# A change to a kernel

A Trainium2 kernel in raw Bass. Each change is traced through the code before it is run; then its result is given, and at the end why.

## The inputs

From the reference program:

~~~python
D_MODEL = 1024
BATCH = 1
SEQ = 512
DEPTH = 1
CHUNK = 64
EPS = 1e-6
GMLP_BLOCK = 128
GMLP_GROUPS = 4
GMLP_GROUP_DIM = 128
GMLP_WIDTH = GMLP_GROUPS * GMLP_GROUP_DIM
HG_HEADS = 8
HG_DK = 128
HG_DV = D_MODEL // HG_HEADS
HG_WIDTH = HG_HEADS * HG_DK
HG_VWIDTH = HG_HEADS * HG_DV
N_BRANCH = 2
D_FF = 4 * D_MODEL
IN_SPLITS = (GMLP_WIDTH, GMLP_WIDTH, HG_WIDTH, HG_WIDTH, HG_VWIDTH, HG_VWIDTH, D_MODEL, D_MODEL)
IN_COLS = sum(IN_SPLITS)
DEPTH_2 = 2
N_EVEN = (DEPTH_2 + 1) // 2
N_ODD = DEPTH_2 // 2
D_FF_2 = 2816
N_MOD = 9
ATT_HEADS = 4
ATT_QK_DIM = 64
ATT_V_DIM = 2 * ATT_QK_DIM
QK_COLS = ATT_HEADS * 2 * ATT_QK_DIM
ATT_WIDTH = ATT_HEADS * ATT_V_DIM
Q_BLOCK = 128
POOL_WINDOWS = (2, 4, 8, 16)
POOL_GROUPS = len(POOL_WINDOWS)
POOL_WIDTH = D_MODEL // 2
POOL_GROUP_DIM = POOL_WIDTH // POOL_GROUPS
AB_IN_WIDTH = 2 * QK_COLS + ATT_WIDTH + POOL_WIDTH
MIX_WIDTH = ATT_WIDTH + POOL_WIDTH
CONV_WIDTH = D_MODEL
CONV_K = 3
_drawn_inputs = setup_inputs
def setup_inputs(seed=0):
    out = dict(first_inputs(seed))
    for name, value in second_inputs(seed + 1).items():
        if name != "x":
            out[name + "_2"] = value
    return out
def setup_inputs(seed=0):
    import zlib
    import numpy as np
    out = dict(_drawn_inputs(seed))
    spreads = {}
    factors = {'gmlp_ln_g': 2.988,
     'gmlp_ln_b': 7.623,
     'hg_norm_g': 2.676,
     'qk_norm_g_2': 8.0,
     'lambda_q1_2': 64.0,
     'lambda_k1_2': 200.0,
     'lambda_q2_2': 4.299,
     'lambda_k2_2': 2.82,
     'subln_g_2': 2.913}
    for name, (base, spread) in spreads.items():
        noise = np.random.default_rng([zlib.crc32(name.encode()), seed]).standard_normal(out[name].shape)
        drawn = base * np.exp(spread * noise) if base else spread * noise
        out[name] = __import__('jax').numpy.asarray(drawn.astype(out[name].dtype))
    for name, factor in factors.items():
        out[name] = (out[name] * factor).astype(out[name].dtype)
    return out
~~~

## The kernel

This version passes the check below. Parts that the changes do not touch are left out, as marked.

~~~python
from contextlib import ExitStack
import concourse.bass as bass
from concourse import mybir
F32 = mybir.dt.float32
F32R = mybir.dt.float32r
I32 = mybir.dt.int32
U8 = mybir.dt.uint8
ALU = mybir.AluOpType
ACT = mybir.ActivationFunctionType
AX = mybir.AxisListType
ds = bass.ds
P = 128
EPS = 1e-6
class Steps:
    def __init__(self, sem, names, reps=1, base=0):
        self.sem, self.names, self.base, self.per = sem, list(names), base, len(names)
        assert len(set(self.names)) == self.per
        self.end = base + reps * self.per
        self.place = {n: k for k, n in enumerate(self.names)}
        self.cursor = 0
    def one(self, name):
        assert self.names[self.cursor % self.per] == name, (name, self.names[self.cursor % self.per])
        self.cursor += 1
        return 1
    def after(self, name, i=0):
        k = self.base + self.place[name] + 1
        return k + i * self.per if isinstance(i, int) else i * self.per + k
    def before(self, i=0):
        return self.base + i * self.per if isinstance(i, int) else i * self.per + self.base
def at(reg, stride, const):
    return reg * stride + const
# ... lines 32 to 37 left out
):
    _, S, D = x.shape
# ... lines 40 to 44 left out
    FF = w_ff1.shape[2]
    FFG = FF // D
    FF2 = ffn_wg_2.shape[3]
    PAIRS = D // PAN
    QUADS = DK // 2
    HALVES = [64, 32, 16, 8, 4, 2, 1]
    LV = len(HALVES)
    LAST = LV - 1
    MODS = w_ada_2.shape[2] // P
    AQ = w_ada_2.shape[2] // FFG
    AC = AQ // P
    LAM_INIT = 0.8 - 0.6 * 1.0
    WIN = (2, 4, 8, 16)
    ZU, ZV = 0, GW
    ZQ, ZF, ZI, ZO, GA, GB = (2 * GW + k * D for k in range(6))
    U_HG = 0
    U_GM = U_HG + 4 * PAIRS
    U_MIX = U_GM + 4
    U_OUT = U_MIX + 4 * PAIRS
    U_FF = U_OUT + 4
    u = U_FF + 8 * FFG
    GROUPS = []
    left = FF2 // P
    while left:
        GROUPS.append(min(8, left))
        left -= GROUPS[-1]
    U_FFN = {}
    U_AB = U_ABO = U_C = U_CO = 0
    for l in range(2):
        for j in range(2):
            if j == 1:
                if l == 0:
                    U_AB, U_ABO, u = u, u + 8, u + 12
                else:
                    U_C, U_CO, u = u, u + 12, u + 16
            for g, n in enumerate(GROUPS):
                U_FFN[l, j, g] = u
                u += n + 4
    U_END = u
    assert U_END % 2 == 0
    SEVEN = [(0, 0), (0, 1), (1, 0), (1, 1)]
    PLAIN_PAIRS = 2
    def seven_from(l, j, g):
        if (l, j, g) == (0, 0, 0):
            return GROUPS[g] // 2
# ... lines 90 to 96 stand in the diff
        return next(u for u, done in enumerate(ADA) if done > o)
    MOD_UNIT = [ada_unit(DK * q + DK + 1) + 1 for q in range(2 * FFG - 1)]
    SEVEN_FIRST = {}
    n_seven = 0
    for l, j in SEVEN:
        for g, n in enumerate(GROUPS):
            SEVEN_FIRST[l, j, g] = n_seven - seven_from(l, j, g)
            n_seven += n // 2 - seven_from(l, j, g)
    ctx = ExitStack()
    with ctx:
        cursor = [(nc.sbuf_usable_end - nc.sbuf_bytes_remaining + 31) // 32 * 32]
        def sb(name, shape, dt, offset=None):
            size = {F32: 4, F32R: 4, I32: 4, U8: 1}[dt]
            for n in shape[1:]:
                size *= n
            if offset is None:
                offset = cursor[0]
                cursor[0] = (offset + size + 31) // 32 * 32
            return nc.alloc_sbuf_tensor_at(name, shape, dt, offset=offset)
        def sem(name):
            return ctx.enter_context(nc.semaphore(name))
        xT = sb("xT", [P, DK, S], F32)
        w_raw = sb("w_raw", [P, 2, UNIT], F32)
        w_hi = sb("w_hi", [P, 2, UNIT], F32R)
        w_lo = sb("w_lo", [P, 2, UNIT], F32R)
        a_hi = sb("a_hi", [P, DK, S], F32R)
        a_lo = sb("a_lo", [P, DK, S], F32R)
        KB = 1024
        arena = cursor[0]
        cursor[0] += 82 * KB
        sq = sb("sq", [P, 2, S], F32)
        stats = sb("stats", [P, 2, S], F32)
        ssq, rstd = stats[:, 0, :], stats[:, 1, :]
        nt_place = cursor[0]
        nt = sb("nt", [P, 2, S], F32)
        ev = sb("ev", [P, 2, 2 * S], F32)
        hid = sb("hid", [P, 2 * S], F32)
        ones = sb("ones", [P, P], F32)
        half_ones = sb("half_ones", [P, P], F32)
        ident = sb("ident", [P, P], F32)
        causal = sb("causal", [P, P], F32)
# ... lines 138 to 160 left out
        b_hi = ar("b_hi", [P, DK, S], F32R, 48)
# ... lines 162 to 229 left out
        row_pairs = [nt[:, :, :]] + [b.rearrange("p (two n) -> p two n", two=2) for b in (ev[:, 0, :], ev[:, 1, :], hid[:, :])]
# ... lines 231 to 266 left out
        out_taken = [sem("out_taken0"), sem("out_taken1")]
# ... lines 268 to 286 left out
        s_f_act, s_f_dve, s_ada = sem("ff_act"), sem("ff_dve"), sem("ada_dve")
# ... lines 288 to 306 left out
        rows = [nt[:, 0, :], nt[:, 1, :], ev[:, 0, 0:S], ev[:, 0, S:2 * S], ev[:, 1, 0:S], ev[:, 1, S:2 * S],
                hid[:, 0:S], hid[:, S:2 * S]]
# ... lines 309 to 313 left out
        for name in NORMS:
            if name == "mix":
# ... lines 316 to 318 left out
                norm_act[name] = Steps(s_n_act, names, base=ba)
                ba = norm_act[name].end
                names = [f"t{k}{half}" for half in "ab" for k in range(DK)] + [f"lo{k}" for k in range(DK)]
                norm_dve[name] = Steps(s_n_dve, names, base=bd)
                bd = norm_dve[name].end
                norm_pe[name] = Steps(s_n_pe, ["suma", "sumb"], base=bp)
                bp = norm_pe[name].end
                continue
            names = [f"sq{k}" for k in range(DK - 1)] + ["sq7a", "lna", "rstda", "hi0a", "hi1a", "sq7b"]
            names += ["hi2a", "hi3a", "lnb", "hi4a", "hi5a", "rstdb", "hi6a", "hi7a"]
            names += [f"hi{k}b" for k in range(DK)]
            names += ["plain_ln", "plain_rstd"] if name == "00" else []
            norm_act[name] = Steps(s_n_act, names, base=ba)
            ba = norm_act[name].end
            names = [f"add{k}" for k in range(DK - 1)] + ["add6b"] + [f"t{k}{half}" for half in "ab" for k in range(DK)]
            names += [f"lo{k}" for k in range(DK)]
            norm_dve[name] = Steps(s_n_dve, names, base=bd)
            bd = norm_dve[name].end
            norm_pe[name] = Steps(s_n_pe, ["suma", "sumb"] + (["plain_sum"] if name == "00" else []), base=bp)
            bp = norm_pe[name].end
        fin_dve = Steps(s_fin_dve, ["sqg", "sqe", "sum7"] + [f"p{k}" for k in range(DK)]
                        + [f"x{k}" for k in range(DK)])
        fr_act = Steps(s_r_act, ["e", "l", "eq", "lq", "rq", "k", "qc", "E0"], reps=PAIRS, base=1)
        fr_dve = Steps(s_r_dve, ["a", "lf", "t"] + [f"cum{j}" for j in range(2 * NT)]
                       + ["T12", "st", "Dr0", "Dl0"], reps=PAIRS)
        hg_act = Steps(s_h_act, ["E1", "eo", "E2", "E3", "lo", "E4", "ro", "E5", "E6", "qz"]
                       + [f"x{h}{j}{i}" for h in range(2) for j in range(NT - 1) for i in range(j + 1, NT)]
                       + ["ekd", "sc0", "sc1", "sqo", "sqh", "lno", "rso", "yh"], reps=PAIRS)
        lv_names = []
        for v in range(LV):
            if v + 1 < LV:
                lv_names += [f"Dr{v + 1}"] + ([f"Dl{v + 1}"] if v + 1 < LAST else [])
            lv_names += [f"Q{v}"] + ([f"K{v}"] if v < LAST else []) + ([f"cp{v - 1}"] if v else [])
            lv_names += ["so"] if v == LV - 2 else []
        hg_dve = Steps(s_h_dve, lv_names + ["kd0", "kd1", f"cp{LV}", f"cp{LAST}", "QQ0", "QQ1", "QQ2", "KD", "sql", "y1", "y2", "yl"],
                       reps=PAIRS, base=1)
        hg_pe = Steps(s_h_pe, [f"s{v}" for v in range(LV)] + ["x0", "x1", "o", "ss"], reps=PAIRS)
        gm_act = Steps(s_g_act, ["gv0", "gu0", "gu1", "ln", "rs", "ws"] + [f"d{g}" for g in range(4)])
        gm_dve = Steps(s_g_dve, [f"bn{t}" for t in range(NT)] + [f"ag{t}" for t in range(NT)]
                       + [f"{n}{t}" for t in range(NT) for n in ("n", "g", "b")] + ["wz", "mb0", "mu0"]
                       + [f"{n}{g + (n != 'dl')}" for g in range(3) for n in ("mb", "mu", "dl")] + ["dl3"])
# ... lines 360 to 367 stand in the diff
        mod_dve = Steps(s_mod, ["mod"], reps=2 * FFG)
        mods = Steps(s_mods, [f"{n}0{j}" for j in range(3) for n in ("gain", "gate")] + ["sub8", "pair"]
                     + [f"{n}1{j}" for j in range(3) for n in ("gain", "gate")])
        ffn_act, ffn_dve = {}, {}
        ba, bd = 0, 1
        for l in range(2):
            for j in range(2):
                for g, n in enumerate(GROUPS):
                    ffn_act[l, j, g] = Steps(s_w_act, ["hi"], reps=n // 2, base=ba)
                    ffn_dve[l, j, g] = Steps(s_w_dve, ["lo"], reps=n // 2, base=bd)
                    ba, bd = ffn_act[l, j, g].end, ffn_dve[l, j, g].end
        x_act = [Steps(s_x_act[b], ["hi"], reps=n_seven) for b in range(5)]
        x_dve = [Steps(s_x_dve[b], ["lo"], reps=n_seven) for b in range(5)]
        x_sum = Steps(s_x_sum, [f"s{m}{c}" for c in "gu" for m in (3, 2, 4, 1)], reps=n_seven)
        y_act = Steps(s_y_act, ["u1g", "u1u", "u2g", "u2u", "u3g", "u3u", "silu21", "silu22", "silu1"], reps=n_seven)
        y_dve = Steps(s_y_dve, ["c11g", "c11u", "c22g", "c22u", "c12g", "mul21", "mul22", "c12u", "mul1"], reps=n_seven)
        y_pe = Steps(s_y_pe, ["p1g", "p2g", "p1u", "p2u", "p6g", "p6u", "p7g", "p7u", "p4g", "p4u"], reps=n_seven)
        t_dve = Steps(s_t_dve, ["step", "r1", "r3", "r2", "r4", "lo2", "lo3", "lo4", "lo1"], reps=len(SEVEN))
        token_dve = Steps(s_b_dve, ["b12", "b11", "b22", "b21"])
        t_act = Steps(s_t_act, ["hi2", "hi3", "hi4", "hi1"], reps=len(SEVEN))
        TILES = [(h, i) for h in range(3) for i in range(NT)] + [(3, i) for i in reversed(range(NT))]
        def score_bank(n):
            return 2 if n > PAIRED and n % 2 else 0
        N_T = len(TILES)
        tile = [f"{h}{i}" for h, i in TILES]
        FILL = [(3, 2), (3, 2), (3, 3), (3, 2), (3, 2), (3, 3), (3, 2), (3, 2), (3, 3),
                (1, 1), (1, 1), (1, 1), (1, 1), (1, 1), (1, 0), (1, 0)]
        PAIRED = 10
        names_a = ["ir", "cr", "hr", "lam", "or", "sq0", "hq0", "ln0", "rs0", "sq1", "hq1", "ln1", "rs1", "e000", "e100"]
        names_d = ["inv", "qs", "l0", "l1", "l2", "l3", "hl0", "hl1", "mx00"]
        names_p = ["n0", "n1", "s00"]
        for k in range(8):
            h, i = TILES[k]
            if i == 0 and h:
                names_a += [f"sqo{h - 1}", f"oq{h - 1}", "hq2"]
            names_a += [f"wt{tile[k]}"] + ([f"lno{h - 1}"] if i == 0 and h else [])
            names_a += [f"e0{tile[k + 1]}", f"e1{tile[k + 1]}"]
            names_p += [f"s{tile[k + 1]}"]
            if i == 0 and h:
                names_p += [f"ss{h - 1}"]
                names_a += [f"rso{h - 1}"]
# ... lines 409 to 440 left out
        cv_act = Steps(s_c_act, ["hi"], reps=PAIRS)
# ... lines 442 to 455 left out
        x_unit = {"ffn": U_OUT, "00": U_FF + 8 * FFG - 4,
# ... lines 457 to 459 left out
        def taken(eng, un, banks=2):
# ... lines 461 to 466 left out
        def _(sp):
# ... lines 468 to 484 left out
            with sp.Fori(1, PAIRS) as i:
                for k, o in enumerate((ZF, ZQ, ZO, ZI)):
                    load(k % 2, at(i, 8, 2 * (U_HG + k) - 2), win[:, :, ds(i * PAN + o, PAN)])
# ... lines 488 to 490 left out
            with sp.Fori(1, PAIRS + 1) as i:
                for k, (w, o) in enumerate(((win, GB), (wub, 0), (win, GA), (wua, 0))):
                    load(k % 2, at(i, 8, 2 * (U_MIX + k - 4) - 2), w[:, :, ds(i * PAN + (o - PAN), PAN)])
            def square(w, u0, n=4):
                v = view(w)
                with sp.Fori(0, n // 2) as i:
                    for k in range(2):
                        load(k, at(i, 4, 2 * (u0 + k) - 2), v[:, :, ds(i * 2 * PAN + k * PAN, PAN)])
# ... lines 499 to 501 left out
            with sp.Fori(0, FFG) as g:
                for k in range(4):
                    load(k % 2, at(g, 16, 2 * (U_FF + k) - 2), wf1[:, :, ds(g * D + k * PAN, PAN)])
                for k in range(4):
                    load(k % 2, at(g, 16, 2 * (U_FF + 4 + k) - 2),
                         wf2[ds(g, 1), :, :, k * PAN:(k + 1) * PAN].rearrange("g p k n -> p (g k) n"))
            def ffn(l, j):
                vg, vu = view(ffn_wg_2[l, j]), view(ffn_wu_2[l, j])
                r0 = 0
                for g, n in enumerate(GROUPS):
                    u0 = U_FFN[l, j, g]
                    with sp.Fori(0, n // 2) as i:
                        load(0, at(i, 4, 2 * u0 - 2), vg[:, :, ds(i * PAN + r0, PAN)])
                        load(1, at(i, 4, 2 * u0), vu[:, :, ds(i * PAN + r0, PAN)])
# ... lines 516 to 537 left out
            with sp.Fori(1, PAIRS // 2 + 1) as i:
                for m in range(6):
                    o = (D, 2 * D, 0)[m % 3] + (m // 3) * PAN
                    load(m % 2, at(i, 12, 2 * (U_C + m - 6) - 2), wc[:, :, ds(i * 2 * PAN + (o - 2 * PAN), PAN)])
# ... lines 542 to 553 left out
        def _(pool):
# ... lines 555 to 559 left out
            pool.affine_select(out=ident[:, :], in_=ident[:, :], compare_op=ALU.not_equal, fill=1.0, base=0,
                               pattern=[[-1, P]], channel_multiplier=1).then_inc(consts_ready, 1)
            pool.affine_select(out=causal[:, :], in_=causal[:, :], compare_op=ALU.is_ge, fill=-1e30, base=0,
# ... lines 563 to 567 left out
            pool.iota(xor_i[:, :], pattern=[[0, P]], base=0, channel_multiplier=1).then_inc(consts_ready, 1)
            pool.iota(col_i[:, :], pattern=[[1, P]], base=0, channel_multiplier=0).then_inc(consts_ready, 1)
            pool.iota(dif_i[:, :], pattern=[[1, P]], base=0, channel_multiplier=-1).then_inc(consts_ready, 1)
# ... lines 571 to 579 left out
            for o in range(2 * FFG * DK):
                l, g, k = o // (FFG * DK), o // DK % FFG, o % DK
# ... lines 582 to 590 left out
            for g, w in enumerate(WIN):
                src = pu[:, g, :]
                sh = 1
                for m in range(w.bit_length() - 1):
                    dst = hid[:, (m % 2) * S:(m % 2 + 1) * S]
# ... lines 596 to 612 left out
        def _(pe):
            def product(slot, un, kc, hi, lo, wait_k=None, ks=None, between=None):
                pe.wait_ge(lo_done, at(un, 2, 1))
                pe.wait_ge(out_taken[slot], at(un, 1, 2 - slot))
# ... lines 617 to 621 left out
                for k, b in order:
# ... lines 623 to 626 left out
                    if k >= DK // 2 and not half_seen:
                        half_seen = True
                        pe.wait_ge(lo_done, at(un, 2, 2))
# ... lines 630 to 637 left out
            def product_tokens(slot, un, wait_k=None, between=None):
                pe.wait_ge(lo_done, at(un, 2, 1))
                pe.wait_ge(out_taken[slot], at(un, 1, 2 - slot))
                o = po[:, slot, :, :].rearrange("p b (t n) -> p (b t) n", n=PAN)
                for t in range(NT):
                    if between is not None and t == NT // 2:
                        between()
                    for k in range(DK):
                        if wait_k is not None and t == 0:
                            wait_k(k)
                        if t == 0 and k == DK // 2:
                            pe.wait_ge(lo_done, at(un, 2, 2))
# ... lines 650 to 769 left out
            def sixteenth(slot, un, tokens, j):
                if j == 0:
                    pe.wait_ge(lo_done, at(un, 2, 2))
                    pe.wait_ge(out_taken[slot], at(un, 1, 2 - slot))
# ... lines 774 to 882 left out
            def down(u0, kc, wait_k, then=None):
                if then is None:
                    with pe.Fori(0, 2) as i:
                        for v in range(2):
                            product(v, i * 2 + u0 + v, kc, b_hi, b_lo, wait_k if v == 0 else None)
                    return
                for v in range(3):
                    product(v % 2, u0 + v, kc, b_hi, b_lo, wait_k if v == 0 else None)
                product_tail(1, u0 + 3, kc, b_hi, b_lo, then)
# ... lines 892 to 901 left out
            def hidden_group(g, first=False, last=False):
                u0 = g * 8 + U_FF
# ... lines 904 to 908 left out
                for v in range(3 if last else 4):
                    product(v % 2, u0 + 4 + v, DK, b_hi, b_lo,
                            (lambda k: pe.wait_ge(s_f_dve, ff_dve.after(f"lo{k // 2}", g))) if v == 0 else None)
                    modulate(ADA_FF + 8 * g + 4 + v)
                if last:
                    product_tail(1, u0 + 7, DK, b_hi, b_lo, "00")
            for g in range(FFG):
                hidden_group(g, first=g == 0, last=g == FFG - 1)
# ... lines 917 to 921 left out
            def last_down(u0, kc, wait_k):
# ... lines 923 to 928 left out
                product(0, u0, kc, b_hi, b_lo, wait_k)
                product(1, u0 + 1, kc, b_hi, b_lo)
                turned(0)
                product(0, u0 + 2, kc, b_hi, b_lo)
# ... lines 933 to 936 left out
                for b, cols_ in ((0, slice(0, S)), (1, H[0]), (1, H[1])):
# ... lines 938 to 942 left out
                    for k in range(kc):
                        wh = w_hi[:, 1, k * PAN + b * P:k * PAN + (b + 1) * P]
                        wl = w_lo[:, 1, k * PAN + b * P:k * PAN + (b + 1) * P]
                        pe.matmul(o, wh, b_hi[:, k, cols_], start=(k == 0), stop=False)
                        pe.matmul(o, wh, b_lo[:, k, cols_], start=False, stop=False)
                        mm = pe.matmul(o, wl, b_hi[:, k, cols_], start=False, stop=(k == kc - 1))
# ... lines 949 to 1028 left out
            def ffn(l, j):
                name = f"{l}{2 * j}"
                then = {(0, 0): "01", (0, 1): "10", (1, 0): "11"}.get((l, j))
                for g, n in enumerate(GROUPS):
# ... lines 1033 to 1047 left out
                    if name == "00" and g == 0:
                        modulation(2 * FFG - 1)
            ffn(0, 0)
            def head_sum(v):
# ... lines 1052 to 1056 left out
                else:
                    pe.wait_ge(s_a_dve, at_dve.after(f"hl{v}"))
                    for b in range(2):
                        c = slice(b * S, (b + 1) * S)
                        pe.matmul(pm[:, 2 + b, :], half_ones_r[:, :], head_squares(b_hi, v)[:, c], start=True, stop=False)
# ... lines 1062 to 1089 left out
            def output_sum(h):
                if h < 2:
                    pe.wait_ge(s_a_dve, at_dve.after(f"ol{h}"))
                    pe.matmul(pm[:, 2, :], out_ones_r[:, :], b_hi[:, 3, :], start=True, stop=False)
# ... lines 1094 to 1128 left out
            def mixed_step(j):
# ... lines 1130 to 1138 left out
                pe.matmul(po[:, 0, b, :], wh, b_hi[:, k, :], start=(j < 2), stop=False)
                pe.matmul(po[:, 0, b, :], wh, b_lo[:, k, :], start=False, stop=False)
                mm = pe.matmul(po[:, 0, b, :], wl, b_hi[:, k, :], start=False, stop=(j >= 14))
# ... lines 1142 to 1181 left out
            def next_mixed(ks):
                for k in ks:
# ... lines 1184 to 1187 left out
                    pe.matmul(po[:, 1, 0, :], wh, b_hi[:, k, :], start=(k == 4), stop=False)
                    pe.matmul(po[:, 1, 0, :], wh, b_lo[:, k, :], start=False, stop=False)
                    mm = pe.matmul(po[:, 1, 0, :], wl, b_hi[:, k, :], start=False, stop=(k == 3))
# ... lines 1191 to 1273 left out
            for k in range(DK):
                wh, wl = w_hi[:, 1, k * PAN + P:(k + 1) * PAN], w_lo[:, 1, k * PAN + P:(k + 1) * PAN]
                pe.matmul(po[:, 1, 1, :], wh, b_hi[:, k, :], start=(k == 0), stop=False)
                pe.matmul(po[:, 1, 1, :], wh, b_lo[:, k, :], start=False, stop=False)
                mm = pe.matmul(po[:, 1, 1, :], wl, b_hi[:, k, :], start=False, stop=(k == DK - 1))
            mm.then_inc(chunk_done, 1)
            product(0, U_ABO + 2, DK, b_hi, b_lo)
            product_tail(1, U_ABO + 3, DK, b_hi, b_lo, "02")
# ... lines 1282 to 1289 left out
        def _(act):
            def done(un):
                act.wait_ge(chunk_done, at(un, 2, 2))
            def weight_hi(un, halves=(0, 1), s=0):
                for h in halves:
                    part = slice(h * UNIT // 2, (h + 1) * UNIT // 2)
                    if h == 0:
                        act.wait_ge(raw_landed[s], at(un - s, 8, 16))
                        if not (isinstance(un, int) and un < 2):
                            act.wait_ge(chunk_done, at(un, 2, -2))
# ... lines 1300 to 1302 left out
            def norm_halves(name, u0):
# ... lines 1304 to 1306 left out
                def square(k, cols_, step):
                    act.activation(sq[:, k % 2, cols_], xT[:, k, cols_], ACT.Square).then_inc(s_n_act, na.one(step))
# ... lines 1309 to 1378 left out
            def first_norm():
                na, nd = norm_act["mix"], norm_dve["mix"]
                def square(j, half):
                    act.wait_ge(s_pre_dve, pre_dve.after(f"x{j}{half}"))
                    h = "ab".index(half)
                    act.activation(sq_mix[:, h, j, :].rearrange("p (b n) -> p b n", b=2),
                                   xT[:, 2 * j:2 * j + 2, H[h]], ACT.Square).then_inc(s_n_act, na.one(f"sq{j}{half}"))
# ... lines 1386 to 1439 left out
            def gate_step(p, step):
# ... lines 1441 to 1443 left out
                elif step == "l":
                    act.wait_ge(s_r_act, fr_act.after("e", p))
                    act.activation(hid[:, :], ev[:, 1, :], ACT.Ln, bias=one_col[:, :])\
# ... lines 1447 to 1493 left out
            def pair(p, more):
# ... lines 1495 to 1561 left out
                act.activation(kl[:, 1, :], flat(pm[:, 0:2, :]), ACT.Square).then_inc(s_h_act, hg_act.one("sqo"))
# ... lines 1563 to 1574 left out
                act.activation(flat(c_hi[:, ds(p * 2, 2), :]), hid[:, :], ACT.Copy)\
# ... lines 1576 to 1594 left out
            with act.Fori(0, PAIRS - 1) as p:
                pair(p, True)
            pair(PAIRS - 1, False)
            act.activation(flat(gu[:, 2:4, :]), flat(sq[:, :, :]), ACT.Gelu).then_inc(s_g_act, gm_act.one("gu1"))
            done(U_GM + 3)
            act.activation(gv[:, :, PAN:2 * PAN], po[:, 1, :, :].rearrange("p b (t n) -> p (b t) n", n=PAN), ACT.Gelu)\
                .then_inc(out_taken[1], 2)
            weight_hi(U_GM + 5, s=1)
            log_exp_table()
            act.wait_ge(s_g_dve, gm_dve.after(f"ag{NT - 1}"))
            act.activation(mv[:, :, 1], mv[:, :, 1], ACT.Ln, bias=eps_col[:, :]).then_inc(s_g_act, gm_act.one("ln"))
            act.wait_ge(s_g_act, gm_act.after("ln"))
            act.activation(mv[:, :, 1], mv[:, :, 1], ACT.Exp, scale=-0.5).then_inc(s_g_act, gm_act.one("rs"))
            def branches(i, first=False):
                u0 = i * 4 + U_MIX
                for v in range(2):
                    done(u0 + 2 * v)
                    act.activation(ev[:, v, :], po[:, 0, :, :].rearrange("p b n -> p (b n)"), ACT.Sigmoid)\
                        .then_inc(out_taken[0], 2)
                    if first and v == 0:
                        act.wait_ge(s_g_pe, gm_pe.after("ws"))
                        act.activation(ws_t[:, :, :].rearrange("p g n -> p (g n)"), pm[:, 0, :], ACT.Copy)\
                            .then_inc(s_g_act, gm_act.one("ws"))
                    weight_hi(u0 + (2 + 2 * v), s=0)
                    weight_hi(u0 + (3 + 2 * v), s=1)
                    if first and v == 0:
                        for g in range(4):
                            act.wait_ge(s_g_dve, gm_dve.after(f"mu{g}"))
                            act.activation(d_hi[:, g, :], gy[:, g, :], ACT.Copy).then_inc(s_g_act, gm_act.one(f"d{g}"))
                act.wait_ge(s_m_dve, mix_dve.after("m", i))
                act.activation(b_hi[:, ds(i * 2, 2), :].rearrange("p b n -> p (b n)"), hid[:, :], ACT.Copy)\
                    .then_inc(s_m_act, mix_act.one("mh"))
            branches(0, first=True)
            with act.Fori(1, PAIRS) as i:
                branches(i)
            norm_halves("ffn", U_OUT)
            def hidden_group(g, last=False):
                for k in range(DK):
                    if k < 4:
                        un = g * 8 + U_FF + k
                        done(un)
# ... lines 1636 to 1644 stand in the diff
            with act.Fori(0, FFG - 1) as g:
                hidden_group(g)
            hidden_group(FFG - 1, last=True)
            def block_hi(batch, l, j, g, i):
                ug = U_FFN[l, j, g] + 2 * i
                w = SEVEN_FIRST[l, j, g] + i
                head = i == seven_from(l, j, g)
                if batch <= 2:
                    act.wait_ge(raw_landed[batch - 1], 8 * ug + 16)
                else:
                    act.wait_ge(s_x_sum, x_sum.after({3: "s2u", 4: "s1g", 5: "s1u", 6: "s4g", 7: "s4u"}[batch], w))
                if head:
                    act.wait_ge(chunk_done, 2 * ug - 2 + 2 * (batch in (3, 7)))
                elif batch <= 5:
                    act.wait_ge(s_y_pe, y_pe.after({1: "p2g", 2: "p2u", 3: "p6u", 4: "p7g", 5: "p7u"}[batch], w - 1))
                else:
                    act.wait_ge(chunk_done, 2 * ug - 2 + 2 * (batch - 6))
                ins = act.activation(batch_out(ring_hi(batch), batch), batch_raw(batch), ACT.Copy)
                if batch <= 5:
                    ins.then_inc(s_x_act[batch - 1], x_act[batch - 1].one("hi"))
                else:
                    ins.then_inc(hi_done, 2)
            def sums_hi(l, j):
                e = SEVEN.index((l, j))
                shift = norm_cols(f"{l}{2 * j}")[1]
                act.wait_ge(s_t_dve, t_dve.after("r4", e))
                for k in range(4):
                    ins = act.activation(t_hi[:, 0, k, :], t_raw[:, 0, k, :], ACT.Identity, bias=shift[:, 4 + k:5 + k])
                ins.then_inc(s_t_act, t_act.one("hi2"))
                for k in range(4):
                    ins = act.activation(t_hi[:, 1, k, :], t_raw[:, 1, k, :], ACT.Identity, bias=small[:, 40 + k:41 + k])
                ins.then_inc(s_t_act, t_act.one("hi3"))
                act.activation(t_hi[:, 2], t_raw[:, 2], ACT.Copy).then_inc(s_t_act, t_act.one("hi4"))
            def first_sum_hi(l, j):
                act.wait_ge(chunk_done, 2 * (U_FFN[l, j, 0] + 2 * PLAIN_PAIRS))
                act.activation(a_hi[:, 0:4, H[1]], t1_raw, ACT.Copy).then_inc(s_t_act, t_act.one("hi1"))
            def hidden_hi(l, j, g, i):
                act.activation(b_hi[:, 2 * i:2 * i + 2, :].rearrange("p b n -> p (b n)"), hid[:, :], ACT.Copy)\
                    .then_inc(s_w_act, ffn_act[l, j, g].one("hi"))
            def seven_taken(l, j, g, i):
                un = U_FFN[l, j, g] + 2 * i
# ... lines 1686 to 1797 left out
            def ffn(l, j, before):
                norm_halves(f"{l}{2 * j}", before)
                for g, n in enumerate(GROUPS):
# ... lines 1801 to 1803 left out
                    with act.Fori(0, n // 2) as i:
# ... lines 1805 to 1811 left out
                        act.activation(b_hi[:, ds(i * 2, 2), :].rearrange("p b n -> p (b n)"), hid[:, :], ACT.Copy)\
# ... lines 1813 to 1820 left out
            ffn_out = ffn(0, 0, U_FF + 8 * FFG - 4)
# ... lines 1822 to 1840 left out
            def squares_hi(v):
                act.wait_ge(s_a_act, at_act.after(f"sq{v}"))
                act.activation(head_squares(b_hi, v), ev[:, v % 2, :], ACT.Copy)\
# ... lines 1844 to 1852 left out
            for v in range(2):
                done(U_AB + 2 + v)
                act.activation(ev[:, v, :], po[:, v, :, :].rearrange("p b n -> p (b n)"), ACT.Square)\
# ... lines 1856 to 1867 left out
            def kept_squares(v):
                act.wait_ge(s_a_dve, at_dve.after(f"xc{v}"))
                act.activation(ev[:, v % 2, :].rearrange("p (two n) -> p two n", two=2),
                               qk[:, :, :].rearrange("p (two f) n -> p two f n", two=2)[:, :, v, :],
                               ACT.Square).then_inc(s_a_act, at_act.one(f"sq{v}"))
# ... lines 1873 to 1881 left out
            def output_squares(h):
                act.wait_ge(s_a_pe, at_pe.after(f"o{tile[NT * h + NT - 1]}"))
                act.activation(ssq[:, :], po[:, 1, 1, :], ACT.Square).then_inc(s_a_act, at_act.one(f"sqo{h}"))
                if h < 2:
                    act.wait_ge(s_a_act, at_act.after(f"sqo{h}"))
                    act.activation(b_hi[:, 3, :], ssq[:, :], ACT.Copy).then_inc(s_a_act, at_act.one(f"oq{h}"))
# ... lines 1888 to 1894 left out
            def output_hi(h):
                act.wait_ge(s_a_dve, at_dve.after(f"y{h}"))
                act.activation(b_hi[:, h, :], hid[:, 0:S], ACT.Copy).then_inc(s_a_act, at_act.one(f"yh{h}"))
            def pooled_hi(g):
                act.wait_ge(s_a_dve, at_dve.after(f"py{g}"))
                act.activation(b_hi[:, 4 + g, :], nt[:, g % 2, :], ACT.Copy).then_inc(s_a_act, at_act.one(f"ph{g}"))
# ... lines 1901 to 1972 left out
            for it in range(PAIRS):
# ... lines 1974 to 1980 left out
                act.activation(b_hi[:, 2 * it:2 * it + 2, :].rearrange("p b n -> p (b n)"), hid[:, :], ACT.Copy)\
# ... lines 1982 to 1993 left out
        def _(dve):
            def done(un):
                dve.wait_ge(chunk_done, at(un, 2, 2))
            def weight_lo(un, halves=(0, 1), s=0):
                for h in halves:
                    part = slice(h * UNIT // 2, (h + 1) * UNIT // 2)
                    dve.wait_ge(hi_done, at(un, 2, h + 1))
# ... lines 2001 to 2098 left out
            for s in (s_h_dve, s_m_dve, s_f_dve, s_w_dve):
# ... lines 2100 to 2165 left out
            def decay(p, step):
# ... lines 2167 to 2172 left out
                dve.scalar_tensor_tensor(ev[:, 1, :], ev[:, 0, :], 0.0, hid[:, :], ALU.min, ALU.subtract)\
# ... lines 2174 to 2202 left out
            def pair(p, more):
# ... lines 2204 to 2310 left out
                dve.scalar_tensor_tensor(hid[:, :], flat(pm[:, 0:2, :]), cols[:, C_HG:C_HG + 1], kl[:, 1, :],
                                         ALU.mult, ALU.mult).then_inc(s_h_dve, hg_dve.one("y1"))
                dve.wait_ge(s_h_dve, hg_dve.after("y1", p))
                dve.tensor_tensor(hid[:, :], hid[:, :], flat(stats[:, :, :]), ALU.mult)\
                    .then_inc(s_h_dve, hg_dve.one("y2"))
                dve.wait_ge(s_h_act, hg_act.after("yh", p))
                dve.tensor_tensor(flat(c_lo[:, ds(p * 2, 2), :]), hid[:, :],
# ... lines 2318 to 2363 left out
            def branches(i, first=False):
                u0 = i * 4 + U_MIX
                for v in range(2):
# ... lines 2367 to 2369 left out
                    dst = hid[:, :] if v == 0 else ev[:, 1, :]
                    if v == 0:
                        dve.wait_ge(s_m_dve, mix_dve.before(i))
# ... lines 2373 to 2384 left out
                dve.tensor_tensor(hid[:, :], hid[:, :], ev[:, 1, :], ALU.add).then_inc(s_m_dve, mix_dve.one("m"))
                weight_lo(u0 + 5, s=1)
                dve.wait_ge(s_m_act, mix_act.after("mh", i))
                dve.tensor_tensor(b_lo[:, ds(i * 2, 2), :].rearrange("p b n -> p (b n)"), hid[:, :],
                                  b_hi[:, ds(i * 2, 2), :].rearrange("p b n -> p (b n)").bitcast(F32),
# ... lines 2390 to 2393 left out
            def add_ada(q, k):
                dve.wait_ge(ada_landed[k % 2], at(q, 8 * DK, 16 * (k // 2 + 1)))
# ... lines 2396 to 2415 left out
            def add_bias(l, g):
                dve.wait_ge(s_mod_pe, mod_pe.after("mod", g + l * FFG))
# ... lines 2418 to 2422 left out
            def block_mods(l):
                dve.wait_ge(s_mod, (l + 1) * FFG)
# ... lines 2425 to 2427 left out
                                             cols[:, C_NG + (3 * l + j) * DK:C_NG + (3 * l + j + 1) * DK],
                                             ALU.add, ALU.mult).then_inc(s_mods, mods.one(f"gain{l}{j}"))
                    dve.tensor_scalar(gate[:, 3 * l + j, :], mod[:, l, m + 2 * DK:m + 3 * DK],
                                      1.0 if j == 1 else 0.5, None, ALU.mult).then_inc(s_mods, mods.one(f"gate{l}{j}"))
            def first_mods():
                block_mods(0)
                dve.tensor_scalar(small[:, 5:6], cols[:, C_SUB:C_SUB + 1], 1.0 - LAM_INIT, None, ALU.mult)\
                    .then_inc(s_mods, mods.one("sub8"))
                dve.wait_ge(s_mods, mods.after("gain00"))
                dve.tensor_tensor(pair_gain[:, :], mgain[:, 0, :], cols[:, C_FINAL:C_FINAL + DK], ALU.mult)\
                    .then_inc(s_mods, mods.one("pair"))
            def ada_part(u):
                for o in range(ADA[u - 1] if u else 0, ADA[u]):
                    q, k = o // DK, o % DK
                    if k == 0 and q:
                        turn_ada(q - 1)
                    if k == 1 and q:
                        sum_ada(q - 1)
                    add_ada(q, k)
                for q, unit in enumerate(MOD_UNIT):
                    if unit == u - 1:
                        add_bias(q // FFG, q % FFG)
                        if q == FFG - 1:
                            first_mods()
            residual(U_OUT, then="ffn", beside=ada_part)
            dve.memset(quarter_sums[:, :], 0.0).then_inc(masks_ready, 1)
            dve.wait_ge(masks_ready, LV + 5)
            for r in range(4):
                for q in range(4):
                    dve.tensor_copy(quarter_sums[32 * q:32 * q + 32, 32 * r:32 * r + 32],
                                    ident[32 * q:32 * q + 32, 32 * q:32 * q + 32]).then_inc(masks_ready, 1)
            dve.tensor_tensor(square_gain[:, :], cols[:, C_FINAL:C_FINAL + DK], cols[:, C_FINAL:C_FINAL + DK], ALU.mult)\
                .then_inc(s_fin_dve, fin_dve.one("sqg"))
            dve.wait_ge(s_fin_dve, fin_dve.after("sqg"))
            dve.tensor_scalar(square_gain[:, :], square_gain[:, :], EPS, None, ALU.add)\
                .then_inc(s_fin_dve, fin_dve.one("sqe"))
            dve.wait_ge(s_fin_dve, fin_dve.after("sqe"))
            dve.tensor_scalar(sum_gain[:, :], ones[:, :], square_gain[:, DK - 1:DK], None, ALU.mult)\
                .then_inc(s_fin_dve, fin_dve.one("sum7"))
            def hidden_group(g, last):
                for k in range(4 if last else DK):
# ... lines 2469 to 2478 stand in the diff
                                          b_hi[:, 2 * k:2 * k + 2, :].rearrange("p b n -> p (b n)").bitcast(F32),
                                          ALU.subtract).then_inc(s_f_dve, ff_dve.one(f"lo{k}"))
                        weight_lo(un + 2, (1,), s=s)
                    else:
                        done(un)
                        dve.wait_ge(out_taken[s], un + (2 - s))
                        for b in range(2):
                            c = 2 * (k - 4) + b
                            dve.tensor_tensor(xT[:, c, :], po[:, s, b, :], xT[:, c, :], ALU.add)\
                                .then_inc(out_taken[s], 1)
                        weight_lo(un + 2, s=s)
                    ada_part(ADA_FF + 8 * g + k)
            for g in range(FFG):
                hidden_group(g, last=g == FFG - 1)
            residual(U_FF + 8 * FFG - 4, then="00", beside=lambda v: ada_part(ADA_FFN - 4 + v))
            def final_norm_step(k):
                if k == 0:
                    dve.wait_ge(s_n_act, norm_act["00"].after("plain_rstd"))
                dve.scalar_tensor_tensor(xT[:, k, :], xT[:, k, :], cols[:, C_FINAL + k:C_FINAL + k + 1], plain_rstd,
                                         ALU.mult, ALU.mult).then_inc(s_fin_dve, fin_dve.one(f"x{k}"))
            def last_residual(u0):
                def added(v, b, cols_=slice(0, S)):
                    c = 2 * v + b
                    got = po[:, 0 if cols_ is H[1] else v % 2, b, cols_]
                    return dve.scalar_tensor_tensor(xT[:, c, cols_], got, gate[:, 5, c:c + 1], xT[:, c, cols_],
                                                    ALU.mult, ALU.add)
                def turned_out(v):
                    dve.wait_ge(s_o_pe, out_pe.after(f"t{v}"))
                    if v == 2:
                        dve.wait_ge(stored[0], 16)
                    dve.tensor_copy(ev[:, v % 2, :], pm[:, 2 * (v % 2):2 * (v % 2) + 2, :].rearrange("p b n -> p (b n)"))\
                        .then_inc(s_o_dve, out_dve.one(f"e{v}"))
                for v in range(3):
                    dve.wait_ge(out_taken[v % 2], u0 + v - v % 2 + 2)
                    for b in range(2):
                        dve.wait_ge(chunk_done, 2 * (u0 + v) + 1 + b)
                        added(v, b).then_inc(out_taken[v % 2], 1)
                    if v < 2:
                        weight_lo(u0 + v + 2, s=v)
                    if v:
                        turned_out(v - 1)
# ... lines 2520 to 2631 left out
            def hidden_lo(l, j, g, i):
                dve.wait_ge(s_w_act, ffn_act[l, j, g].after("hi", i))
                dve.tensor_tensor(b_lo[:, 2 * i:2 * i + 2, :].rearrange("p b n -> p (b n)"), hid[:, :],
                                  b_hi[:, 2 * i:2 * i + 2, :].rearrange("p b n -> p (b n)").bitcast(F32),
                                  ALU.subtract).then_inc(s_w_dve, ffn_dve[l, j, g].one("lo"))
            def seven_taken(l, j, g, i):
# ... lines 2638 to 2678 left out
                dve.wait_ge(s_w_dve, ffn_dve[l, j, g].before(i))
                first_block("u", hid[:, 0:QT])
# ... lines 2681 to 2693 left out
                if head:
                    fourth_block("u", hid[:, 3 * QT:4 * QT])
# ... lines 2696 to 2701 left out
                else:
                    lo(3)
                    fourth_block("u", hid[:, 3 * QT:4 * QT])
# ... lines 2705 to 2710 left out
                dve.tensor_tensor(hid[:, 2 * QT:3 * QT], ev[:, 0, 2 * QT:3 * QT], first_bank(1), ALU.mult)\
# ... lines 2712 to 2714 left out
                dve.tensor_tensor(hid[:, 3 * QT:4 * QT], hid[:, 3 * QT:4 * QT], ev[:, 0, 3 * QT:4 * QT], ALU.mult)\
# ... lines 2716 to 2722 left out
                second_block("u", hid[:, QT:2 * QT])
# ... lines 2724 to 2731 left out
                dve.tensor_tensor(hid[:, 0:2 * QT], hid[:, 0:2 * QT], ev[:, 0, 0:2 * QT], ALU.mult)\
# ... lines 2733 to 2761 left out
            def seven_group(l, j, g, n):
                if g == 0:
                    raw_sums(l, j)
                for i in range(seven_from(l, j, g)):
# ... lines 2766 to 2773 left out
                    dve.wait_ge(s_w_dve, ffn_dve[l, j, g].before(i))
                    dve.tensor_tensor(hid[:, :], ev[:, 0, :], po[:, 1, :, :].rearrange("p b n -> p (b n)"),
# ... lines 2776 to 2786 left out
            def last_mods(v):
                if v == 0:
                    add_bias(1, FFG - 1)
                if v == 1:
                    block_mods(1)
            def ffn(l, j, before):
                for g, n in enumerate(GROUPS):
                    fd, fa = ffn_dve[l, j, g], ffn_act[l, j, g]
                    def pair(i):
# ... lines 2796 to 2802 left out
                        dve.wait_ge(s_w_dve, fd.before(i))
                        dve.tensor_tensor(hid[:, :], ev[:, 0, :], po[:, 1, :, :].rearrange("p b n -> p (b n)"),
# ... lines 2805 to 2807 left out
                        dve.tensor_tensor(b_lo[:, ds(i * 2, 2), :].rearrange("p b n -> p (b n)"), hid[:, :],
                                          b_hi[:, ds(i * 2, 2), :].rearrange("p b n -> p (b n)").bitcast(F32),
# ... lines 2810 to 2812 left out
                    if (l, j, g) == (0, 0, 0):
                        for i in range(n // 2):
                            pair(i)
                        turn_ada(2 * FFG - 1)
                        sum_ada(2 * FFG - 1)
# ... lines 2818 to 2830 left out
            ffn(0, 0, U_FF + 8 * FFG - 4)
# ... lines 2832 to 2851 left out
            def squares_lo(v):
                dve.wait_ge(s_a_act, at_act.after(f"hq{v}"))
                dve.tensor_tensor(head_squares(b_lo, v), ev[:, v % 2, :], head_squares(b_hi, v).bitcast(F32),
                                  ALU.subtract).then_inc(s_a_dve, at_dve.one(f"hl{v}"))
            def output_squares_lo(h):
                dve.wait_ge(s_a_act, at_act.after(f"oq{h}"))
                dve.tensor_tensor(b_lo[:, 3, :], ssq[:, :], b_hi[:, 3, :].bitcast(F32), ALU.subtract)\
# ... lines 2859 to 2909 left out
            def pooled_lo(g):
                dve.wait_ge(s_a_act, at_act.after(f"ph{g}"))
                dve.tensor_tensor(b_lo[:, 4 + g, :], nt[:, g % 2, :], b_hi[:, 4 + g, :].bitcast(F32), ALU.subtract)\
                    .then_inc(s_a_dve, at_dve.one(f"pl{g}"))
            def output_scaled(h):
# ... lines 2915 to 2917 left out
                dve.scalar_tensor_tensor(hid[:, 0:S], po[:, 1, 1, :], small[:, 5:6], rstd[:, :],
                                         ALU.mult, ALU.mult).then_inc(s_a_dve, at_dve.one(f"y{h}"))
            def output_lo(h):
                dve.wait_ge(s_a_act, at_act.after(f"yh{h}"))
                dve.tensor_tensor(b_lo[:, h, :], hid[:, 0:S], b_hi[:, h, :].bitcast(F32), ALU.subtract)\
# ... lines 2923 to 2986 left out
            for it in range(PAIRS):
# ... lines 2988 to 3007 left out
                dve.tensor_tensor(hid[:, :].rearrange("p (b n) -> p b n", b=2), cy[:, :, :], po[:, u0 % 2, :, :],
                                  ALU.mult).then_inc(out_taken[u0 % 2], 2)
                dve.wait_ge(s_c_act, cv_act.after("hi", it))
                dve.tensor_tensor(b_lo[:, 2 * it:2 * it + 2, :].rearrange("p b n -> p (b n)"), hid[:, :],
                                  b_hi[:, 2 * it:2 * it + 2, :].rearrange("p b n -> p (b n)").bitcast(F32),
# ... lines 3013 to 3040 left out
~~~

## The check

Each version is built for the chip and then run in the instruction-level simulator with its race detector on. The run must end, and the outputs must be finite and agree with the reference within bounds. A version can fail by a data race, a semaphore race, a deadlock, NaN or inf, wrong values, a read of memory that it has not written, or a refusal by the build. The simulator fills memory that was never written with NaN and refuses most reads of bytes that still belong to an earlier tile.

## Change 1, to the kernel above

~~~diff
--- before.py
+++ after.py
@@ -90,7 +90,7 @@
         return PLAIN_PAIRS if g == 0 else 0
     def first_by_seven(l, j, g, i):
         return g == (1 if (l, j) == (0, 0) else 0) and i == seven_from(l, j, g)
-    ADA = [2, 4, 6, 6] + [7, 8, 9, 10, 12, 15, 16, 17, 18, 20, 22, 24, 25, 27, 29, 32, 33, 34, 36, 38, 40, 41, 43, 45, 47, 48, 49, 50, 52, 53, 54, 54, 55, 56, 57, 58, 60, 62, 64, 64]
+    ADA = [1, 2, 3, 3, 4, 5, 7, 9, 10, 13, 15, 17, 18, 21, 23, 25, 26, 29, 31, 33, 34, 37, 39, 40, 41, 43, 45, 48, 49, 51, 53, 56, 56, 56, 56, 56, 57, 58, 60, 62, 64, 64, 64, 64]
     ADA_FF = 4
     ADA_FFN = ADA_FF + 8 * FFG
     def ada_unit(o):
@@ -360,8 +360,8 @@
         gm_pe = Steps(s_g_pe, ["ws", "mix"])
         mix_act = Steps(s_m_act, ["mh"], reps=PAIRS)
         mix_dve = Steps(s_m_dve, ["m", "ml"], reps=PAIRS, base=1)
-        ff_act = Steps(s_f_act, [f"hi{v}" for v in range(4)], reps=FFG)
-        ff_dve = Steps(s_f_dve, [f"{n}{v}" for v in range(4) for n in ("hid", "lo")], reps=FFG, base=1)
+        ff_act = Steps(s_f_act, [f"{n}{v}" for v in range(4) for n in ("hid", "hi")], reps=FFG)
+        ff_dve = Steps(s_f_dve, [f"lo{v}" for v in range(4)], reps=FFG, base=1)
         ada = Steps(s_ada, [f"a{k}" for k in range(DK)], reps=2 * FFG)
         asum = Steps(s_asum, ["tr", "rd"], reps=2 * FFG)
         mod_pe = Steps(s_mod_pe, ["mod"], reps=2 * FFG)
@@ -1636,9 +1636,11 @@
                         act.activation(ev[:, k % 2, :], po[:, k % 2, :, :].rearrange("p b n -> p (b n)"), ACT.Relu)\
                             .then_inc(out_taken[k % 2], 2)
                         weight_hi(un + 2, (0,), s=k % 2)
-                        act.wait_ge(s_f_dve, ff_dve.after(f"hid{k}", g))
-                        act.activation(b_hi[:, 2 * k:2 * k + 2, :].rearrange("p b n -> p (b n)"), hid[:, :],
-                                       ACT.Copy).then_inc(s_f_act, ff_act.one(f"hi{k}"))
+                        act.wait_ge(out_taken[k % 2], at(g, 8, U_FF + k + 4 - k % 2))
+                        act.wait_ge(s_f_dve, ff_dve.after(f"lo{k - 1}", g) if k else ff_dve.before(g))
+                        act.activation(hid[:, :], ev[:, k % 2, :], ACT.Square).then_inc(s_f_act, ff_act.one(f"hid{k}"))
+                        act.activation(b_hi[:, 2 * k:2 * k + 2, :].rearrange("p b n -> p (b n)"), ev[:, k % 2, :],
+                                       ACT.Square).then_inc(s_f_act, ff_act.one(f"hi{k}"))
                         weight_hi(un + 2, (1,), s=k % 2)
                     elif not last:
                         weight_hi(g * 8 + (U_FF + 2 + k), s=k % 2)
@@ -2469,10 +2471,6 @@
                     un = g * 8 + U_FF + k
                     s = k % 2
                     if k < 4:
-                        dve.wait_ge(out_taken[s], un + (4 - s))
-                        dve.wait_ge(s_f_dve, ff_dve.after(f"lo{k - 1}", g) if k else ff_dve.before(g))
-                        dve.tensor_tensor(hid[:, :], ev[:, s, :], ev[:, s, :], ALU.mult)\
-                            .then_inc(s_f_dve, ff_dve.one(f"hid{k}"))
                         weight_lo(un + 2, (0,), s=s)
                         dve.wait_ge(s_f_act, ff_act.after(f"hi{k}", g))
                         dve.tensor_tensor(b_lo[:, 2 * k:2 * k + 2, :].rearrange("p b n -> p (b n)"), hid[:, :],
~~~

### Trace

1. The hunks in order.
 a. `ADA`: a new cumulative table of how many of the 64 add steps DVE has done by each unit. It moves `MOD_UNIT`, and with it `turn_ada`, `sum_ada`, `add_bias`, `first_mods` on DVE and the modulation products on PE.
 b. `ff_act` gains four `hid` steps (8 per group) and `ff_dve` loses them (4 per group, base 1): `s_f_act`, `s_f_dve`.
 c. ACT `hidden_group`: new waits on `out_taken[k % 2]` and `s_f_dve`. A Square of `ev` goes into `hid` and a second Square into `b_hi`, in place of a Copy of `hid`.
 d. DVE `hidden_group`: two waits and the multiply into `hid` go.

2. Table length. `ada_part` indexes `ADA[u]` for u = 0..2 in the residual, 4 + 8g + k in the groups, `ADA_FFN - 4 + v` = 32..34 in the second residual, and 36..43 for eight units in the first FFN group. That needs 44 entries. The new list has 4 + 40. It never decreases, ends at 64 = 2·4·8, and 64 is reached at index 40. No add is lost or repeated, because each call runs from `ADA[u - 1]` to `ADA[u]`, and the table does not rise at units 3 and 35, which have no call.

3. Where do modulations land? `ada_unit(8q + 9)` is the first index whose entry exceeds 9, 17, 25, 33, 41, 49, 57. In the new list: index 8 (10), 12 (18), 16 (26), 20 (34), 25 (43), 29 (51), 37 (58). So `MOD_UNIT` = 9, 13, 17, 21, 26, 30, 38, against 8, 13, 18, 22, 27, 32, 40 before. DVE's `add_bias` follows one unit later: 10, 14, 18, 22, 27, 31, 39, all units on which `ada_part` is called.

4. Does PE call for each of these? In `hidden_group`, `modulate(ADA_FF + 8 * g + 4 + v)` covers 9 (g=0, k=5), 17 (g=1, k=5) and 26 (g=2, k=6). Units 13, 21 and 30 are first-half products (k = 1, 1, 2), whose call is in omitted lines 904–908. The old table used such units too, 13 (k=1) and 22 (k=2), so that path must serve k=1 and k=2. Unit 38 is the first product of FFN pair 1; the old 40 was the first product of pair 2. That loop is omitted as well, but the position within the pair is unchanged.

5. Can PE and DVE wait on each other? For q=0 DVE finishes `sum_ada(0)` in part 8, PE issues the modulation at unit 9, and DVE's `add_bias` waits `s_mod_pe` in part 10. DVE's part 8 needs only `done` of the unit it accompanies, and PE has issued that unit by unit 9. At the tightest, q=6: sum in part 37, product at 38, bias at 39. The direction is always forward, so there is no cycle.

6. Could a sum be overwritten before the previous modulation read it? `turn_ada(q)` comes at the first entry over 8q + 8: q=1 at 11, q=2 at 15, q=3 at 19, q=4 at 24, q=5 at 28, q=6 at 36. `add_bias(q - 1)`, which waits for the PE product, is at 10, 14, 18, 22, 27, 31. Each turn follows it in DVE order. `turn_ada(7)` follows all pairs, hence 39. `first_mods` is in part 22, ahead of norm "00". Safe on the printed lines; the PSUM bank of the modulation is omitted.

7. Counts for b. DVE seeds `s_f_dve` to 1 at line 2100. `before(g)` = 1 + 4g and `after("lo3", g)` = 5 + 4g, which equals `before(g+1)`. ACT increments run hid0, hi0, … hi3: 8 per group, `after("hi0", 0)` = 2, `after("hi3", 3)` = 32. `one` is called in the order hid, hi per k, in the Fori body and again for the last group, so the cursor assertion holds. PE uses only `lo` names in the printed lines.

8. Can DVE's wait for hi0 at 2 be met by other increments? It needs both hid0 and hi0, and hid1 cannot issue until lo0 is counted. So only these two reach 2, and `hid` is complete when DVE subtracts.

9. Read after write of `ev` on ACT. The Relu adds 2 to `out_taken[k % 2]`. The new wait is g·8 + U_FF + k + 4 − k%2, with U_FF = 16 + 4 + 16 + 4 = 40: for g=0, k=0 it is 44, and k=1 also 44 on slot 1; for g=3, k=3, 24 + 40 + 3 + 4 − 1 = 70. That equals the removed DVE threshold `un + (4 - s)`. PE started that unit only at a count two lower, and the Relu supplies those two. The pipeline hazard on one engine is therefore closed by a semaphore.

10. Who last touched `hid` before ACT overwrites it? Within a group, `lo{k - 1}` on DVE, awaited; across groups `before(g)`, that is lo3. At g=0, k=0 `before(0)` = 1 is already true, so norm "ffn" must be checked: `rows` ends in `hid[:, 0:S]` and `hid[:, S:2 * S]`, read by DVE's lo6 and lo7. `done(40)` on ACT needs PE's product over all eight `a_lo` slices, which needs lo7. That orders it, provided the omitted per-k wait is there, and a_lo's reader needs it in any case.

11. Overwriting `ev`: the Relu at k+2 writes the half Square k read. ACT at k+1 waits lo{k}, which DVE issues only after hi{k} completed. For the next group, Relu 0 follows k=3's wait on lo2, and Relu 1 follows the wait on lo3. After the last group DVE's norm "00" rows reuse `ev` and `hid`, and DVE has waited hi3 = 32.

12. `b_hi` against PE's earlier reads: Square k of group g+1 comes after `done` of that group's first unit, which PE issues behind the previous group's down products; the PSUM page of the Trainium skill says matmuls complete in program order. PE's new reads wait `lo`, which follows hi.

13. Values and legality. ACTIVATE writes SBUF with the fp32 or float32r output already used by the Copy. Both Squares read the same `ev`, so `hid − b_hi` is the rounding remainder as before. The scalar activation page puts square at a 1 ULP budget, a negligible change.

14. Removed DVE waits: did they protect weights? `weight_lo(un + 2)` waits `hi_done`, and ACT raises that only after `chunk_done` 2·un + 2, so `w_lo` is free. On cycles: ACT at k waits lo{k−1}; DVE's lo{k−1} waits hi{k−1} and weight half 0, both issued earlier on ACT. It advances.

15. Forecast: the riskiest new access is ACT's Square into `hid`, closed by `s_f_dve` lo{k−1}, and at the start by `done(un)`. What remains is omitted modulation placement (units 30 and 38) and whether the `ada` helpers use `hid` as scratch. Nothing printed fails, so a pass is expected.

Verdict before the run: it passes the check (chance of passing: 84 in 100).

### Result

The version passed the check. It also gave the right result on a Trainium2 chip.

## Why change 1 passed

A near version deadlocked:

~~~text
DeadlockException: Deadlock detected!
simulate(): machine quiescent with 9 timeline(s) still parked — deadlock:
  The program has branches, so an instruction said to be still to come may never run.
  Core 0: DVE is stuck at I-21279 (EventSemaphore, just before kernel.py:2409): ada_dve (Sem145) is 62 and must be >= 64. Everything found on this core that adds to it has run; DVE I-21260 (TensorScalarPtr, kernel.py:2402) is the last in program order.
[cut]
~~~

From that version to this one (the hunks that bear on the fault; 3 others are left out):

~~~diff
--- before.py
+++ after.py
@@ -91,5 +91,5 @@
     def first_by_seven(l, j, g, i):
         return g == (1 if (l, j) == (0, 0) else 0) and i == seven_from(l, j, g)
-    ADA = [1, 2, 3, 3, 4, 5, 7, 8, 9, 11, 14, 16, 17, 18, 20, 22, 24, 25, 27, 30, 32, 33, 34, 36, 39, 40, 41, 43, 45, 47, 48, 49, 50, 51, 52, 52, 53, 55, 56, 57, 58, 60, 62, 62]
+    ADA = [1, 2, 3, 3, 4, 5, 7, 9, 10, 13, 15, 17, 18, 21, 23, 25, 26, 29, 31, 33, 34, 37, 39, 40, 41, 43, 45, 48, 49, 51, 53, 56, 56, 56, 56, 56, 57, 58, 60, 62, 64, 64, 64, 64]
     ADA_FF = 4
     ADA_FFN = ADA_FF + 8 * FFG
~~~

The easiest place to break is the end of `ADA`. `ada_part` issues only the adds between `ADA[u - 1]` and `ADA[u]`, so their total is the table's last value, provided the table does not rise at a unit without a call. `Steps(s_ada, ..., reps=2 * FFG)` with FFG = 4 and DK = 8 names 64 adds. After the first FFN group's pairs, DVE calls `turn_ada(2 * FFG - 1)` and `sum_ada(2 * FFG - 1)`.

The near version's table ends `60, 62, 62`, so adds 62 and 63 are never issued. Its message shows DVE waiting for `ada_dve` at 62 where 64 is required, with everything found that adds to it already run. The waiting line is left out; it is likely in `turn_ada`. This table ends `62, 64, 64, 64, 64`, so all 64 adds run before that wait. The rule comes from the code and the message: a wait cannot exceed the increments issued.

Three hunks between the near version and this one are left out, so the near version's message cannot be taken to test the move of the square to ACT. There the code decides. ACT waits `ff_dve.after(f"lo{k - 1}", g) if k else ff_dve.before(g)` before overwriting `hid`. Its `out_taken` threshold (44 for the first two k, 70 for the last) orders Square after Relu. DVE's subtraction waits `hi{k}`.

The version also gave right results on a chip; no chip run of the near version is shown.

The trace in hindsight. Step 2 decided it: 44 entries, reaching 64 = 2·4·8 at index 40. The recounts of `MOD_UNIT`, the turn and bias parts, and the semaphore values in steps 3 to 9 agree with the code.

Step 5 is false where it says part 8 "needs only `done` of the unit it accompanies". Part 8 runs add 9, and `add_ada(1, 1)` also waits `ada_landed[1]` for 64 + 16 = 80.

Steps 2, 4, 6, 7 (the seeding body) and 10 lean on left-out lines. The result settles step 15's doubts for this version: units 30 and 38 are served, and no helper's use of `hid` failed the check.

To carry over. When a hand-written cumulative schedule is replaced, check its last entry against the total that the later wait needs, as well as its length and the positions derived from it.
